# A change to a kernel

A Trainium2 kernel in raw Bass. Each change is traced through the code before it is run; then its result is given, and at the end why.

## The inputs

From the reference program:

~~~python
D_MODEL = 1024
BATCH = 1
SEQ = 256
DEPTH = 2
CHUNK = 64
N_MEM = 256
N_BRANCH = 5
BRANCH_WIDTH = D_MODEL // 2
N_HEADS = 4
HEAD_DIM = BRANCH_WIDTH // N_HEADS
SB_BLOCK = 128
GMLP_BLOCK = 128
GM_GROUPS = 4
CONV_WIDTH = 4
ROPE_BASE = 10000.0
EPS = 1e-6
_first_inputs = first_inputs
_narrow_inputs = first_inputs
XA_HEADS = 4
XA_HD = D_MODEL // XA_HEADS
W_A = D_MODEL
H_A = 8
HD_A = W_A // H_A
CONV_A = 4
C_RG = 8.0
W_B = D_MODEL // 2
POOL_WINDOWS = (2, 4, 8, 16)
G_B = len(POOL_WINDOWS)
HD_B = W_B // G_B
IN_AB = 2 * W_A + W_B
OUT_AB = W_A + W_B
CONV_C = 31
D_FF = 3 * D_MODEL
CONV_F = 3
N_EVEN = (DEPTH + 1) // 2
N_ODD = DEPTH // 2
_drawn_inputs = setup_inputs
def setup_inputs(seed=0):
    out = dict(first_inputs(seed))
    for name, value in second_inputs(seed + 1).items():
        if name != "x":
            out[name + "_2"] = value
    return out
def setup_inputs(seed=0):
    import zlib
    import numpy as np
    out = dict(_drawn_inputs(seed))
    spreads = {}
    factors = {'ab_norm_2': 6.898,
     'a_conv_b_2': 4.79,
     'a_gate_x_b_2': 8.0,
     'a_gate_a_b_2': 8.0,
     'b_group_b_2': 8.0,
     'c_norm_2': 25.709,
     'c_b_pw1_2': 47.451,
     'c_dw_b_2': 36.162,
     'c_ln_g_2': 33.012,
     'c_ln_b_2': 64.0,
     'c_b_pw2_2': 52.904,
     'xa_norm_2': 8.0,
     'xa_mem_norm_2': 8.0,
     'f_norm_2': 4.029,
     'f_dw_b_2': 8.0,
     'final_norm_2': 7.738}
    for name, (base, spread) in spreads.items():
        noise = np.random.default_rng([zlib.crc32(name.encode()), seed]).standard_normal(out[name].shape)
        drawn = base * np.exp(spread * noise) if base else spread * noise
        out[name] = jnp.asarray(drawn.astype(out[name].dtype))
    for name, factor in factors.items():
        out[name] = (out[name] * factor).astype(out[name].dtype)
    return out
~~~

## The kernel

This version passes the check below. Parts that the changes do not touch are left out, as marked.

~~~python
import concourse.bass as bass
import numpy as np
from concourse import mybir
from contextlib import ExitStack
F32 = mybir.dt.float32
F32R = mybir.dt.float32r
I32 = mybir.dt.int32
ACT = mybir.ActivationFunctionType
ALU = mybir.AluOpType
AX = mybir.AxisListType
P = 128
S, D = 256, 1024
NT, KD = S // P, D // P
DEPTH = 2
W = D // 2
H, HD = 4, P
# ... lines 17 to 33 left out
C_ID, C_TRI, C_LKM, C_NB, C_MLN, C_GMM = 0, 128, 256, 640, 1024, 1152
C_DEC, C_INV, C_ONE = 1280, 2304, 2368
# ... lines 36 to 41 left out
    for at, inner, valid, other in ((C_LKM, -1.0, 0.0, -1.0), (C_NB, 0.0, -BIG, 0.0)):
# ... lines 43 to 49 left out
        at = C_DEC + 2 * P * h
# ... lines 51 to 58 left out
class Count:
# ... lines 60 to 66 left out
    def enter(self, stage, restart=False):
        self.now[0] = stage
        if restart:
            self.n = 0
# ... lines 71 to 82 left out
    def at(self, name, stage=None):
        if self.known is None:
            return 1
        return self.known[stage or self.stage, name]
    def has(self, name):
        return self.known is not None and (self.stage, name) in self.known
def build(nc, A, out, known):
    kn = known or [None] * 4
    now = [None]
    PC, SC, VC, GC = (Count(kn[i], now) for i in range(4))
    ctx = ExitStack()
    with ctx:
        def sb(name, shape, dt=F32):
            return ctx.enter_context(nc.sbuf_tensor(name, shape, dt))
        def sem(name):
            return ctx.enter_context(nc.semaphore(name))
        xs = sb("x_tokens", [P, NT, D])
        h_hi = sb("h_hi", [P, KD, S], F32R)
        h_lo = sb("h_lo", [P, KD, S], F32R)
        memT = sb("mem_features", [P, KD, S])
        raw = sb("weights_raw", [P, RAW, 1024])
        w_hi = sb("weights_hi", [P, SPLIT, 1024], F32R)
        w_lo = sb("weights_lo", [P, SPLIT, 1024], F32R)
        arena = sb("arena", [P, 24, 1024])
# ... lines 107 to 112 stand in the diff
        trig = sb("cos_sin", [P, 2, NT, 64])
        pos_i = sb("positions_int", [P, NT], I32)
        pos_f = sb("positions_float", [P, NT])
        bif = sb("gate_biases", [H, 2])
# ... lines 117 to 123 left out
        pe_done, act_done, vec_done, pool_done = (sem(n) for n in ("pe_done", "act_done", "vec_done", "pool_done"))
        raw_full = [sem(f"raw{i}_full") for i in range(RAW)]
        raw_free = [sem(f"raw{i}_free") for i in range(RAW)]
        hi_done = [sem(f"split{i}_hi_done") for i in range(SPLIT)]
        split_full = [sem(f"split{i}_full") for i in range(SPLIT)]
# ... lines 129 to 134 stand in the diff
        def tok(i):
            return arena[:, i, :].rearrange("p (t n) -> p t n", t=NT)
        def tok4(i):
            return arena[:, i, :].rearrange("p (t h n) -> p t h n", t=NT, h=H)
        def feat(i, n=1):
            return sec(i, n).rearrange("p (j s) -> p j s", s=S)
        def con(at, n=P):
            return cst[:, at:at + n]
        ident, ones = con(C_ID), con(C_ONE)
        def two(*names):
            return [(n, i) for n in names for i in range(2)]
        def four(*names):
            return [(n, i) for n in names for i in range(4)]
        GATES = lambda b: two(f"yT{b}") + four(f"gate{b}", f"up{b}")
        ORDER = {
            "pro": four("memT"),
            "L": ([("cols", 0)] + four("hT") + two("sbq", "sbk", "sbv", "sbz", "mk", "mv") + four("sbs")
                  + two("mlq", "mlk") + four("sbw") + two("mlv", "mlo", "mlz") + [("mlif", 0)]
                  + two("sby") + [("mlifT", 0)] + two( "rtq", "rtk", "rtv", "rtz") + [("mle", 0)] + four("mld", "mls")
                  + two("gmu", "gmv") + [("mln", 0)] + two("mly", "gmz") + two("rqT", "rkT") + four("rts")
# ... lines 155 to 166 stand in the diff
        PLACE, BEFORE = {}, {}
        for stage, order in ORDER.items():
            last = {}
# ... lines 170 to 183 left out
        def bank(C, name, i=0):
            return ps[PLACE[C.stage, name, i]]
        def halves(b):
# ... lines 187 to 217 left out
        def rest_units():
            got = []
            def add(split, units):
                got.extend((split, u) for u in units)
# ... lines 222 to 231 stand in the diff
                    if j < 6:
                        square(True, "f_w_up_2", l, j, 6 + j)
                    if j:
                        add(False, singles(dn[:, 4 * j - 4:4 * j, :]))
            def head_weights(name):
                return A[name][0].rearrange("h i j -> i h j")
            square(True, "ab_w_in_2", 0, 2, 3)
            add(False, [head_weights("a_gate_a_w_2"), head_weights("a_gate_x_w_2")])
            square(True, "ab_w_in_2", 0, 0, 1, 4)
# ... lines 241 to 249 stand in the diff
            return got
        KINDS = [sp_ for sp_, _ in layer_units(0)]
# ... lines 252 to 270 left out
        class Units:
            def __init__(self):
                self.l, self.plan = None, RPLAN
            def enter(self, l, plan):
                self.l, self.plan = l, plan
                self.splits = [u for u in plan if u[2] is not None]
# ... lines 277 to 288 left out
        def _(sp):
            sp.dma_start(cst[:, :], A["constants"]).then_inc(const_in, 16)
            sp.dma_start(xs[:, :, :], A["x"][0].rearrange("(t p) d -> p t d", p=P)).then_inc(x_in, 16)
            def load(src, r, l, before):
                kind, n = before
# ... lines 294 to 297 left out
                if l is not None:
                    sp.sem_inc(spare, 1)
                k, m = src.shape[1], src.shape[2]
                dst = raw[:, r, 0:k * m].rearrange("p (k m) -> p k m", k=k)
                if m < 64:
                    with nc.allow_non_contiguous_dma(reason="eight gate columns"):
                        sp.dma_start(dst, src).then_inc(raw_full[r], 16)
                else:
                    sp.dma_start(dst, src).then_inc(raw_full[r], 16)
# ... lines 307 to 316 left out
        def _(pool):
            GC.enter("pro")
            def link(ins, *names):
                ins.then_inc(pool_done, GC(*names))
                pool.wait_ge(pool_done, GC.n)
            def mem_gain(col, dst, c):
                for k in range(KD):
# ... lines 324 to 364 stand in the diff
            at = 0
            for name in ("ab_norm_2", "a_conv_w_2", "a_conv_b_2", "a_gate_x_b_2", "a_gate_a_b_2", "a_lambda_2",
                         "b_group_b_2", "b_scale_2"):
                ap = A[name][0]
# ... lines 369 to 377 left out
            dw = A["c_dw_w_2"][0].rearrange("k (r c) -> (k r) c", c=P)
            put(2, 0, dw[0:124, :])
            put(3, 0, dw[124:248, :])
            for l in range(DEPTH):
                at = 0
                for name in ("xa_norm_2", "xa_mem_norm_2", "f_norm_2", "f_dw_w_2", "f_dw_b_2"):
                    ap = A[name][l]
                    ap = ap.rearrange("k (r c) -> (k r) c", c=P) if len(ap.shape) == 2 else ap.rearrange(r128, c=P)
                    put(4 + l, at, ap)
                    at += ap.shape[0]
# ... lines 388 to 405 stand in the diff
                ins.then_inc(act_done, SC(*names))
                act.wait_ge(act_done, SC.n)
            units = Units()
            def emit(r, use, q, _):
                act.wait_ge(raw_full[r], units.count(16 * LAYER_UNITS // RAW, 16 * use))
                act.wait_ge(split_free[q % SPLIT], units.count(LAYER_SPLIT // SPLIT, q // SPLIT + 1))
                nc.scalar.activation(w_hi[:, q % SPLIT, :], raw[:, r, :], ACT.Copy).then_inc(hi_done[q % SPLIT], 1)
            split = splitter(act, SC, units, emit)
            def filled(name, i=0):
                split(PC.split_at((name, i)), AHEAD, PC.unit_at((name, i)))
                act.wait_ge(pe_done, PC.at((name, i)))
# ... lines 417 to 420 left out
            def copy(dst, name, i, func=ACT.Copy, *marks, view=None, **kw):
                b = filled(name, i)
                link(nc.scalar.activation(dst, (view(b) if view else b[:, :]), func, **kw), ("free", name, i), *marks)
            def rstd(name, n):
                act.wait_ge(vec_done, after_vec(name + ".ms"))
                link(nc.scalar.activation(st[:, 1, 0:n], st[:, 0, 0:n], ACT.Ln))
                link(nc.scalar.activation(st[:, 1, 0:n], st[:, 1, 0:n], ACT.Exp, scale=-0.5), name + ".rstd")
            def sums(src, name):
                for t in range(NT):
                    link(nc.scalar.activation(sec(22), src[:, t, :], ACT.Square, accum_out=st[:, 0, t:t + 1]),
                         *([name + ".ss"] if t else []))
# ... lines 432 to 437 stand in the diff
                        k = 2 * i + j
                        link(nc.scalar.activation(h_hi[:, k, :], b[:, j, :], ACT.Copy, scale=c[:, col + k:col + k + 1]),
                             *(["hT%d" % i] if j else []))
            SC.enter("pro")
            units.enter(None, [])
            act.wait_ge(mem_in, 32)
            act.wait_ge(pool_done, GC.at("eps", "pro"))
# ... lines 445 to 453 left out
            act.wait_ge(pe_done, PC.at("end"))
            act.wait_ge(vec_done, after_vec("end"))
            act.sem_inc(arrived, 1)
            act.wait_ge(arrived, 3)
            act.sem_clear(act_done)
            act.sem_clear(pe_done)
            act.sem_clear(vec_done)
            act.sem_clear(pool_done)
            act.sem_clear(arrived)
            act.sem_inc(go, 1)
            with act.Fori(0, DEPTH) as l:
# ... lines 465 to 467 left out
                act.wait_ge(go, l + 1)
                act.sem_inc(spare, 1)
# ... lines 470 to 536 left out
                def head_norm(name):
                    act.wait_ge(vec_done, after_vec(name + ".cen"))
                    act.wait_ge(pool_done, GC.at("mloz"))
# ... lines 540 to 563 left out
                def gates(b):
# ... lines 565 to 569 left out
                    elif b == 0:
                        act.wait_ge(pool_done, GC.at("mloz"))
# ... lines 572 to 589 left out
                act.wait_ge(act_done, SC.n)
                act.sem_inc(arrived, 1)
            def plain_norm(col, name="h"):
                norm_T(col, cols2, name)
            assert known is None or SC.split == LAYER_SPLIT
            SC.enter("AB", True)
            SC.split = 0
            units.enter(None, RPLAN)
            act.wait_ge(go, DEPTH + 1)
            act.sem_inc(spare, 1)
# ... lines 600 to 610 stand in the diff
            plain_norm(COL_AB)
            for i in range(4):
                b = halves(filled("rec", i))
                for j in range(2):
                    ft = 2 * i + j
# ... lines 616 to 621 stand in the diff
                    for j in range(2):
# ... lines 623 to 628 stand in the diff
            for k in range(KD):
                link(nc.scalar.activation(feat(6, 2)[:, k, :], feat(6, 2)[:, k, :], ACT.Exp, scale=lam[:, 2, k:k + 1]),
# ... lines 631 to 652 stand in the diff
                    b = filled("s", h)
                    for t in range(NT):
                        link(nc.scalar.activation(pr[:, h * 512 + t * S:h * 512 + (t + 1) * S], b[:, t * S:(t + 1) * S], ACT.Exp,
                                                  scale=1.0 / 16, bias=st[:, 4, 2 * h + t:2 * h + t + 1],
# ... lines 657 to 662 left out
            def ffn(l):
                SC.enter(f"F{l}")
                act.wait_ge(vec_done, after_vec("end", f"X{l}"))
                plain_norm(COL_F[l] + 16)
                w0, b0 = COL_F[l] + 24, COL_F[l] + 96
                for j in range(6):
# ... lines 669 to 671 left out
                    for i in range(2):
                        b = halves(filled(f"g{j}", i))
                        for q in range(2):
                            f, ft = 2 * i + q, 4 * j + 2 * i + q
                            link(nc.scalar.activation(c[:, f, :], b[:, q, :], ACT.Identity, scale=cols2[:, w0 + 48 + ft:w0 + 49 + ft],
                                                      bias=cols2[:, b0 + ft:b0 + ft + 1]), f"tap{ft}")
# ... lines 678 to 684 left out
            for i in range(4):
                b = halves(filled("cb", i))
                for j in range(2):
                    ft = 2 * i + j
                    c = COL_C + 16 + ft
                    link(nc.scalar.activation(feat(0, 2)[:, ft, :], b[:, j, :], ACT.Sigmoid, bias=cols2[:, c:c + 1]),
                         *([("free", "cb", i), f"cb{i}"] if j else []))
            w0 = COL_C + 48
            for ft in range(KD):
                act.wait_ge(vec_done, after_vec(f"glu{ft}"))
# ... lines 695 to 700 stand in the diff
            link(nc.scalar.activation(sec(13)[:, 0:S], sec(13)[:, 0:S], ACT.Ln))
            link(nc.scalar.activation(sec(13)[:, 0:S], sec(13)[:, 0:S], ACT.Exp, scale=-0.5), "rstd")
            act.wait_ge(vec_done, after_vec("xhat"))
# ... lines 704 to 714 left out
        def _(dve):
            def link(ins, *names):
                ins.then_inc(vec_done, VC(*names))
                dve.wait_ge(vec_done, VC.n)
            tt, ts, stt = nc.vector.tensor_tensor, nc.vector.tensor_scalar, nc.vector.scalar_tensor_tensor
# ... lines 720 to 725 left out
            def filled(name, i=0):
                split(PC.split_at((name, i)), AHEAD, PC.unit_at((name, i)))
                dve.wait_ge(pe_done, PC.at((name, i)))
                return bank(VC, name, i)
            def after_act(name, stage=None):
                split(SC.split_at(name, stage))
                return SC.at(name, stage)
            def mean_square(name, n, width):
                dve.wait_ge(act_done, after_act(name + ".ss"))
                link(ts(st[:, 0, 0:n], st[:, 0, 0:n], 1.0 / width, EPS, ALU.mult, ALU.add), name + ".ms")
            def low_part(col, c):
                for i in range(4):
                    b = halves(filled("hT", i))
                    dve.wait_ge(act_done, after_act("hT%d" % i))
# ... lines 740 to 743 left out
            def normalise(src, dst, name, mark):
                mean_square(name, NT, D)
                dve.wait_ge(act_done, after_act(name + ".rstd"))
                for t in range(NT):
                    link(ts(dst[:, t, :], src[:, t, :], st[:, 1, t:t + 1], None, ALU.mult), *([mark] if t else []))
# ... lines 749 to 752 left out
            dve.wait_ge(mem_in, 32)
# ... lines 754 to 774 left out
            dve.wait_ge(act_done, after_act("trig"))
            link(ts(pos_f[:, :], pos_f[:, :], 1.0, None, ALU.mult), "end")
            dve.sem_inc(arrived, 1)
            with dve.Fori(0, DEPTH) as l:
# ... lines 779 to 781 left out
                dve.wait_ge(go, l + 1)
                dve.sem_inc(spare, 1)
# ... lines 784 to 786 left out
                for h in range(H):
                    e = sbr[:, h * TRI:(h + 1) * TRI]
                    b = bank(VC, "sbs", h)
                    dve.wait_ge(act_done, after_act(f"sbln{h}"))
                    link(stt(e, b[:, 0:TRI], 0.0, e, ALU.max, ALU.add))
                    link(tt(e, e, con(C_LKM, TRI), ALU.mult), f"sblk{h}")
                for n, (name, s) in enumerate((("mlq", 11), ("mlk", 12))):
                    for i in range(2):
                        b = halves(filled(name, i))
                        for j in range(2):
                            ft = 2 * i + j
                            dve.wait_ge(act_done, after_act(f"{name}.tap{ft | 1}"))
# ... lines 799 to 805 left out
                for h in range(H):
                    e = sbr[:, h * TRI:(h + 1) * TRI]
                    b = filled("sbw", h)
                    link(stt(e, b[:, 0:TRI], 0.0, con(C_NB, TRI), ALU.min, ALU.add), f"sblog{h}", ("free", "sbw", h))
                for t in range(NT):
                    b = filled("sby", t)
# ... lines 812 to 818 stand in the diff
                link(stt(gr[:, 0, :], gr[:, 0, :], 0.0, gr[:, 1, :], ALU.min, ALU.subtract))
                link(ts(gr[:, 1, :], gr[:, 0, :], 0.0, 1.0, ALU.mult, ALU.add))
# ... lines 821 to 826 left out
                for name, s, d in (("rtq", 0, 17), ("rtk", 1, 18)):
                    dve.wait_ge(act_done, after_act(name + "1"))
# ... lines 829 to 839 left out
                for h in range(H):
                    e = mlr[:, h * TRI:(h + 1) * TRI]
                    b = filled("mls", h)
                    dve.wait_ge(act_done, after_act(f"mld{h}"))
                    link(stt(e, b[:, 0:TRI], HD ** -0.5, e, ALU.mult, ALU.mult), f"mlsc{h}", ("free", "mls", h))
                dve.wait_ge(act_done, after_act("mln.abs"))
                link(tt(st[:, 2, :], st[:, 3, :], st[:, 2, :], ALU.max))
                link(nc.vector.reciprocal(st[:, 2, :], st[:, 2, :]))
                def head_norm(name, gate):
# ... lines 849 to 852 left out
                    dve.wait_ge(act_done, after_act(name + ".sq"))
                    link(nc.vector.tensor_reduce(st[:, 6, :], sec(9).rearrange("p (g n) -> p g n", g=8), AX.X, ALU.add))
                    link(ts(st[:, 0, :], st[:, 6, :], 1.0 / HD, EPS, ALU.mult, ALU.add), name + ".ms")
                    dve.wait_ge(act_done, after_act(name + ".rstd"))
# ... lines 857 to 862 left out
                dve.wait_ge(pool_done, GC.at("mloz"))
                head_norm("ml", 10)
                for t in range(NT):
                    dve.wait_ge(act_done, after_act(f"gmv{t}"))
# ... lines 867 to 876 left out
                dve.wait_ge(act_done, after_act("gm.rstd"))
                for t in range(NT):
                    link(ts(tok(20)[:, t, :], tok(20)[:, t, :], st[:, 7, 2 * t:2 * t + 1], st[:, 1, t:t + 1], ALU.subtract, ALU.mult))
                dve.wait_ge(small2_in, (l + 1) * 48)
# ... lines 881 to 888 left out
                dve.wait_ge(act_done, after_act("rtz1"))
# ... lines 890 to 900 left out
                dve.wait_ge(act_done, after_act("gmz1"))
                link(tt(sec(21), sec(21), sec(19), ALU.mult), "gmy")
                dve.wait_ge(act_done, after_act("xae3"))
                link(nc.vector.reciprocal(st[:, 5, :], st[:, 5, :]))
                mg = sec(11, 2).rearrange("p (t n) -> p t n", t=NT)
                def merge(b):
                    g = sec(8 if b % 2 == 0 else 19, 2).rearrange("p (t n) -> p t n", t=NT)
                    dve.wait_ge(act_done, after_act(f"gate{b}"))
# ... lines 909 to 928 left out
                dve.wait_ge(act_done, after_act("post.rstd"))
# ... lines 930 to 933 left out
                dve.sem_inc(arrived, 1)
            assert known is None or VC.split == LAYER_SPLIT
            VC.enter("AB", True)
            VC.split = 0
# ... lines 938 to 945 stand in the diff
            dve.wait_ge(act_done, after_act("lam.ln"))
            link(tt(lam[:, 1, :], lam[:, 1, :], lam[:, 0, :], ALU.add))
# ... lines 948 to 951 left out
            for i in range(4):
                b = halves(filled("rec", i))
                for j in range(2):
                    ft = 2 * i + j
                    dve.wait_ge(act_done, after_act(f"rec.tap{ft | 1}"))
                    for d in range(1, 4):
                        c = COL_AB + 8 + 8 * (3 - d) + ft
# ... lines 959 to 964 stand in the diff
            link(ts(sec(10, 2), sec(8, 2), 1.0, None, ALU.add))
            link(nc.vector.reciprocal(sec(10, 2), sec(10, 2)))
            link(stt(sec(8, 2), sec(8, 2), 2.0, sec(10, 2), ALU.mult, ALU.mult), "mult2")
            dve.wait_ge(act_done, after_act("mult"))
# ... lines 969 to 972 left out
            dve.wait_ge(act_done, after_act("gate"))
            link(tt(sec(10, 2), sec(10, 2), sec(0, 2), ALU.mult), "ya")
            dve.wait_ge(act_done, after_act("pu"))
            src = feat(12)
            for d in range(4):
# ... lines 978 to 984 left out
                src = dst
# ... lines 986 to 1002 left out
            def cross(l):
# ... lines 1004 to 1011 left out
                for h in range(H):
                    dve.wait_ge(act_done, after_act(f"e{h}"))
# ... lines 1014 to 1018 left out
            def ffn(l):
# ... lines 1020 to 1022 left out
                w0 = COL_F[l] + 24
                for j in range(6):
                    c = feat(6 + j % 2)
                    for i in range(2):
                        b = halves(filled(f"g{j}", i))
                        for q in range(2):
                            f, ft = 2 * i + q, 4 * j + 2 * i + q
                            dve.wait_ge(act_done, after_act(f"tap{ft | 1}"))
# ... lines 1031 to 1035 left out
                    dve.wait_ge(act_done, after_act(f"gelu{j}"))
# ... lines 1037 to 1046 left out
            for i in range(4):
                b = halves(filled("ca", i))
                dve.wait_ge(act_done, after_act(f"cb{i}"))
                for j in range(2):
                    ft = 2 * i + j
# ... lines 1052 to 1064 stand in the diff
            link(tt(feat(6, 2), feat(4, 2), bc, ALU.subtract), "cen")
            b = filled("var", 0)
            link(ts(sec(13)[:, 0:S], b[:, 0:S], 1.0 / D, EPS, ALU.mult, ALU.add), ("free", "var", 0), "var")
            dve.wait_ge(act_done, after_act("rstd"))
# ... lines 1069 to 1077 left out
        def _(pe):
# ... lines 1079 to 1082 left out
            def begin(name, i=0):
                before = BEFORE[PC.stage, name, i]
                if before is not None:
                    key = ("free", *before)
                    if SC.has(key):
                        pe.wait_ge(act_done, SC.at(key))
# ... lines 1089 to 1093 left out
            def end(ins, name, i=0):
                ins.then_inc(pe_done, PC((name, i)))
            def give_back():
                while owed:
                    free, n = owed.pop(0)
                    pe.wait_ge(pe_done, n)
                    pe.sem_inc(free, 1)
# ... lines 1101 to 1149 left out
            def project(kind, name, src=None, i0=0):
                (proj_T if kind == "T" else proj_F)(name, src, i0)
# ... lines 1152 to 1167 left out
            def turn(name, i, src, cols_per=2):
                b = halves(begin(name, i))
                for j in range(2):
                    for t in range(NT):
                        ins = nc.tensor.transpose(b[:, j, t * P:(t + 1) * P], src[:, t, (2 * i + j) * P:(2 * i + j + 1) * P], ident)
                end(ins, name, i)
# ... lines 1174 to 1180 left out
            pe.wait_ge(vec_done, VC.at("mem.n"))
# ... lines 1182 to 1184 left out
            for free in raw_free + split_free:
                pe.sem_inc(free, 1)
            pe.wait_ge(pe_done, PC.n)
            PC.marks["pro", "end"] = PC.n
            pe.sem_inc(arrived, 1)
            with pe.Fori(0, DEPTH) as l:
                PC.enter("L", True)
                PC.split = PC.unit = 0
# ... lines 1193 to 1199 stand in the diff
                norm_T()
                project("F", "sbq")
                project("F", "sbk")
                project("T", "sbv")
                project("T", "sbz")
                pe.wait_ge(pool_done, GC.at("mTg"))
                mTg = feat(15, 2)
# ... lines 1207 to 1248 left out
                pe.wait_ge(act_done, SC.at("sbw3"))
                for t in range(NT):
                    mix("sby", t, sbr, tok(2))
                pe.wait_ge(act_done, SC.at("mlif"))
# ... lines 1253 to 1273 left out
                pe.wait_ge(act_done, SC.at("mlk"))
# ... lines 1275 to 1294 left out
                pe.wait_ge(act_done, SC.at("rkT1"))
# ... lines 1296 to 1309 left out
                pe.wait_ge(act_done, SC.at("xaq1"))
# ... lines 1311 to 1322 left out
                def gates(b_, ready):
# ... lines 1324 to 1328 left out
                    pe.wait_ge(act_done, SC.at(f"yT{b_}"))
                    wide(f"up{b_}", feat(23), 0, 1)
                gates(0, "y01")
                for h in range(H):
                    pe.wait_ge(act_done, SC.at(f"xae{h}"))
# ... lines 1334 to 1340 left out
                pe.wait_ge(act_done, SC.at("xap3"))
# ... lines 1342 to 1355 left out
                pe.wait_ge(act_done, SC.at("mgT"))
# ... lines 1357 to 1359 left out
                pe.wait_ge(pe_done, PC.n)
                pe.sem_inc(arrived, 1)
# ... lines 1362 to 1368 left out
            pe.wait_ge(go, DEPTH + 1)
            pe.sem_inc(spare, 1)
            pe.wait_ge(rows2_in, ROWS2)
            for i, tiles in enumerate(([(0, 80, 0), (1, 48, COL_C), (2, 124, COL_C + 48), (3, 124, COL_C + 172), (4, 120, COL_F[0])],
# ... lines 1373 to 1386 stand in the diff
                for i in range(4):
                    pe.wait_ge(vec_done, VC.at(f"xr{i}"))
                    b = halves(begin(name, i))
# ... lines 1390 to 1404 left out
            owed.append((free, PC.n))
            pe.wait_ge(vec_done, VC.at("yb1"))
# ... lines 1407 to 1423 stand in the diff
                        for d in range(2):
                            ins = mm(b[:, t, :], q[:, 2 * h + d, t * P:(t + 1) * P], k[:, 2 * h + d, :], start=d == 0, stop=d == 1)
                    end(ins, "s", h)
                for h in range(H):
                    pe.wait_ge(vec_done, VC.at(f"pn{h}"))
                    b = halves(begin("p", h))
                    for m in range(2):
                        for t in range(NT):
# ... lines 1432 to 1438 stand in the diff
                    for d in range(2):
                        for m in range(2):
# ... lines 1441 to 1444 left out
                pe.wait_ge(act_done, SC.at("oT"))
# ... lines 1446 to 1462 left out
            PC.enter("C")
            norm_T()
# ... lines 1465 to 1470 stand in the diff
                ins = mm(b[:, 0:S], ones, feat(4, 2)[:, k, :], start=k == 0, stop=k == KD - 1)
            end(ins, "mu", 0)
            pe.wait_ge(act_done, SC.at("sq"))
# ... lines 1474 to 1477 left out
            pe.wait_ge(act_done, SC.at("silu"))
# ... lines 1479 to 1485 left out
COL_AB, COL_C, COL_F = 0, 80, (376, 496)
ROWS2 = 25 * 16
# ... lines 1488 to 1493 left out
def kernel(**inputs):
# ... lines 1495 to 1501 left out
    known, before = None, ()
    while known != before:
        before = known
        nc = _bacc.Bacc("TRN2", target_bir_lowering=False, num_devices=1)
        A = {n: nc.dram_tensor(f"in_{n}_dram", arrays[f"in_{n}_dram"].shape,
# ... lines 1507 to 1512 left out
~~~

## The check

Each version is built for the chip and then run in the instruction-level simulator with its race detector on. The run must end, and the outputs must be finite and agree with the reference within bounds. A version can fail by a data race, a semaphore race, a deadlock, NaN or inf, wrong values, a read of memory that it has not written, or a refusal by the build. The simulator fills memory that was never written with NaN and refuses most reads of bytes that still belong to an earlier tile. The race detector takes semaphore waits and drains, with what follows from them, as order. Queue order serves between TensorE's matmuls and transposes, except in the row-tile case below; on another engine it does not order a compute instruction's write after an earlier compute instruction's read, whatever the distance. It also counts as data races, when nothing orders them, two engines on one PSUM bank and 32-partition quadrant, reads included; two matmuls from different row tiles of one tiling mode into one bank and quadrant; and two Pool instructions in which different Q7 cores both read or both write the same 16 partitions, the cores being counted from each operand's start partition. A wait on an engine's compute instruction covers its earlier compute instructions. Most reads of SBUF or PSUM bytes last written under another tensor's name are refused, padding included.

## Change 1, to the kernel above

~~~diff
--- before.py
+++ after.py
@@ -107,6 +107,7 @@
         cst = sb("constants_sb", [P, C_ALL])
         wsT = sb("spatial_weights", [P, 4, P])
         rows = sb("vector_rows", [P, P])
+        rows2 = sb("vector_rows_2", [P, 6 * P])
         cols = sb("vector_columns", [P, 52])
         cols2 = sb("vector_columns_2", [P, 616])
         brow = sb("row_vectors", [P, 2048])
@@ -129,6 +130,7 @@
         split_free = [sem(f"split{i}_free") for i in range(SPLIT)]
         const_in, x_in, mem_in, small_in = sem("const_in"), sem("x_in"), sem("mem_in"), sem("small_in")
         small2_in, rows2_in, out_done = sem("small2_in"), sem("rows2_in"), sem("out_done")
+        rows_in = sem("rows_in")
         arrived, go, spare = sem("layer_arrived"), sem("layer_go"), sem("spare")
         def sec(i, n=1):
             return arena[:, i:i + n, :].rearrange("p a n -> p (a n)")
@@ -155,12 +157,12 @@
                   + [("wsT", 0)] + two("xaq", "xaz", "rty") + four("xas") + two("gmy")
                   + GATES(0) + four("xap") + GATES(1) + two("xay") + GATES(2) + GATES(3) + GATES(4)
                   + four("mgT", "o")),
-            "AB": ([("cols2", i) for i in range(2)] + four("memT", "hT") + four("rec", "ga", "gx") + four("gate")
+            "AB": ([("cols2", i) for i in range(2)] + four("hT", "rec", "memT", "ga", "gx", "gate")
                    + two("pu", "pl") + four("o")),
-            "C": four("hT", "cb", "ca") + two("mu", "var") + four("o"),
+            "C": four("hT", "cb", "ca", "k", "v") + two("mu", "var") + four("o"),
         }
         for s in range(DEPTH):
-            ORDER[f"X{s}"] = four("hT", "q", "k", "v", "s", "p", "oT", "o")
+            ORDER[f"X{s}"] = (four("k", "v") if s == 0 else []) + four("hT", "q", "s", "p", "oT", "o")
             ORDER[f"F{s}"] = (four("hT") + [("o", i) for i in range(4)]
                               + [g for j in range(6) for g in two(f"g{j}", f"u{j}")])
         HELD = {"sbw": "sbs"}
@@ -222,10 +224,12 @@
             def square(split, name, l, *cols):
                 for c in cols:
                     add(split, pairs(half(kmaj(A[name][l]), c)))
+            def memory_units(l):
+                for name in ("xa_wk_2", "xa_wv_2"):
+                    square(False, name, l, 0, 1)
             def cross_units(l):
                 square(True, "xa_wq_2", l, 0, 1)
-                for name in ("xa_wk_2", "xa_wv_2", "xa_wo_2"):
-                    square(False, name, l, 0, 1)
+                square(False, "xa_wo_2", l, 0, 1)
             def ffn_units(l):
                 dn = kmaj(A["f_w_down_2"][l])
                 for j in range(7):
@@ -241,9 +245,11 @@
             add(False, [head_weights("b_group_w_2")])
             for j in range(3):
                 add(False, singles(kmaj(A["ab_w_out_2"][0])[:, 4 * j:4 * j + 4, :]))
+            memory_units(0)
             cross_units(0)
             ffn_units(0)
             square(True, "c_w_pw1_2", 0, 2, 3, 0, 1)
+            memory_units(1)
             square(False, "c_w_pw2_2", 0, 0, 1)
             cross_units(1)
             ffn_units(1)
@@ -324,41 +330,19 @@
                     ins = nc.gpsimd.tensor_scalar(dst[:, k, :], memT[:, k, :], c[:, col + k:col + k + 1], None, ALU.mult)
                 ins.then_inc(pool_done, GC("mTg"))
             nc.gpsimd.memset(epsc[:, :], EPS).then_inc(pool_done, GC("eps"))
-            pool.dma_start(arena[:, 0:2, :], A["mem"][0].rearrange("(t p) d -> p t d", p=P)).then_inc(mem_in, 16)
-            with nc.allow_non_contiguous_dma(reason="one position per partition"):
-                pool.dma_start(pos_i[:, :], A["positions"][0].rearrange("(t p) -> p t", p=P)).then_inc(mem_in, 16)
-            with pool.Fori(0, DEPTH) as l:
-                GC.enter("L", True)
-                r128 = "(r c) -> r c"
-                pool.wait_ge(go, l + 1)
-                pool.sem_inc(spare, 1)
+            r128 = "(r c) -> r c"
+            def load_rows(l):
                 for src, r0, n in ((A["norm_pre"][l].rearrange(r128, c=P), 0, 8),
                                    (A["mem_norm"][l].rearrange(r128, c=P), 8, 8),
                                    (A["conv_q"][l].rearrange("k (r c) -> (k r) c", c=P), 16, 16),
                                    (A["conv_k"][l].rearrange("k (r c) -> (k r) c", c=P), 32, 16),
                                    (A["gm_bs"][l], 48, 4)):
-                    pool.dma_start(rows[r0:r0 + n, :], src).then_inc(small_in, 16)
-                for n, name in enumerate(("b_igate", "b_fgate")):
-                    with nc.allow_non_contiguous_dma(reason="one bias per partition"):
-                        pool.dma_start(bif[:, n:n + 1], A[name][l].rearrange("(h a) -> h a", a=1)).then_inc(small_in, 16)
-                for name, o, n in (("norm_post", 0, D), ("gm_ln_g", D, W), ("gm_ln_b", D + W, W)):
-                    pool.dma_start(brow[:, o:o + n], A[name][l].rearrange("(a n) -> a n", a=1).to_broadcast([P, n])).then_inc(small2_in, 16)
-                pool.wait_ge(act_done, SC.at("cols"))
-                mem_gain(8, feat(15, 2), cols)
-                pool.wait_ge(act_done, SC.at("mlz"))
-                nc.gpsimd.tensor_tensor(sec(10), sec(10), sec(9), ALU.mult).then_inc(pool_done, GC("mloz"))
-                pool.wait_ge(pool_done, GC.n)
-                pool.sem_inc(arrived, 1)
-                pool.wait_ge(arrived, (l + 1) * 4)
-                pool.sem_inc(spare, 1)
-                for s in (pe_done, act_done, vec_done, pool_done):
-                    pool.sem_clear(s)
-                pool.sem_inc(go, 1)
-            GC.enter("AB", True)
-            pool.wait_ge(go, DEPTH + 1)
-            pool.sem_inc(spare, 1)
-            R = lambda t: arena[:, 20, t * P:(t + 1) * P]
-            r128 = "(r c) -> r c"
+                    pool.dma_start(rows[r0:r0 + n, :], src).then_inc(rows_in, 16)
+            pool.dma_start(arena[:, 0:2, :], A["mem"][0].rearrange("(t p) d -> p t d", p=P)).then_inc(mem_in, 16)
+            with nc.allow_non_contiguous_dma(reason="one position per partition"):
+                pool.dma_start(pos_i[:, :], A["positions"][0].rearrange("(t p) -> p t", p=P)).then_inc(mem_in, 16)
+            load_rows(0)
+            R = lambda t: rows2[:, t * P:(t + 1) * P]
             todo = []
             def put(t, r, ap):
                 todo.append((R(t)[r:r + ap.shape[0], :], ap))
@@ -388,18 +372,44 @@
                 assert at == 120
             for dst, src in todo:
                 pool.dma_start(dst, src).then_inc(rows2_in, 16)
-            pool.dma_start(arena[:, 0:2, :], A["mem_2"][0].rearrange("(t p) d -> p t d", p=P)).then_inc(mem_in, 16)
+            assert len(todo) * 16 == ROWS2
+            with pool.Fori(0, DEPTH) as l:
+                GC.enter("L", True)
+                pool.wait_ge(go, l + 1)
+                pool.sem_inc(spare, 1)
+                for n, name in enumerate(("b_igate", "b_fgate")):
+                    with nc.allow_non_contiguous_dma(reason="one bias per partition"):
+                        pool.dma_start(bif[:, n:n + 1], A[name][l].rearrange("(h a) -> h a", a=1)).then_inc(small_in, 16)
+                for name, o, n in (("norm_post", 0, D), ("gm_ln_g", D, W), ("gm_ln_b", D + W, W)):
+                    pool.dma_start(brow[:, o:o + n], A[name][l].rearrange("(a n) -> a n", a=1).to_broadcast([P, n])).then_inc(small2_in, 16)
+                pool.wait_ge(act_done, SC.at("cols"))
+                load_rows(DEPTH - 1)
+                mem_gain(8, feat(15, 2), cols)
+                pool.wait_ge(act_done, SC.at("mlz"))
+                nc.gpsimd.tensor_tensor(sec(10), sec(10), sec(9), ALU.mult).then_inc(pool_done, GC("mloz"))
+                pool.wait_ge(pool_done, GC.n)
+                pool.sem_inc(arrived, 1)
+                pool.wait_ge(arrived, (l + 1) * 4)
+                pool.sem_inc(spare, 1)
+                for s in (pe_done, act_done, vec_done, pool_done):
+                    pool.sem_clear(s)
+                pool.sem_inc(go, 1)
+            GC.enter("AB", True)
+            pool.wait_ge(go, DEPTH + 1)
+            pool.sem_inc(spare, 1)
+            pool.dma_start(arena[:, 18:20, :], A["mem_2"][0].rearrange("(t p) d -> p t d", p=P)).then_inc(mem_in, 16)
             pool.dma_start(brow[:, 0:D], A["c_b_pw2_2"].to_broadcast([P, D])).then_inc(mem_in, 16)
             pool.dma_start(brow[:, D:2 * D], A["final_norm_2"].rearrange("(a d) -> a d", a=1).to_broadcast([P, D]))\
                 .then_inc(mem_in, 16)
             pool.dma_start(sec(17), A["windows"]).then_inc(mem_in, 16)
-            assert len(todo) * 16 == ROWS2
             for l in range(DEPTH):
                 GC.enter(f"X{l}")
-                pool.wait_ge(vec_done, VC.at("end", "AB" if l == 0 else "C"))
-                pool.wait_ge(act_done, SC.at("end", "AB" if l == 0 else "C"))
-                pool.wait_ge(pe_done, PC.at("end", "AB" if l == 0 else "C"))
-                mem_gain(COL_F[l] + 8, feat(12, 2), cols2)
+                if l == 0:
+                    pool.wait_ge(vec_done, VC.at("mem.n", "AB"))
+                    pool.wait_ge(act_done, SC.at("memT", "AB"))
+                else:
+                    pool.wait_ge(pe_done, PC.at("end", "X0"))
+                mem_gain(COL_F[l] + 8, feat(18, 2), cols2)
         @block.scalar
         def _(act):
             def link(ins, *names):
@@ -432,6 +442,8 @@
             def norm_T(col, c, name="h"):
                 sums(xs, name)
                 rstd(name, NT)
+                gains(col, c)
+            def gains(col, c):
                 for i in range(4):
                     b = halves(filled("hT", i))
                     for j in range(2):
@@ -600,11 +612,6 @@
             for i, (c, n) in enumerate(((0, COL_F[1]), (COL_F[1], 120))):
                 b = filled("cols2", i)
                 link(nc.scalar.activation(cols2[:, c:c + n], b[:, 0:n], ACT.Copy), ("free", "cols2", i), f"cols2{i}")
-            act.wait_ge(mem_in, 6 * 16)
-            sums(arena[:, 0:2, :], "mem")
-            rstd("mem", NT)
-            for i in range(4):
-                copy(memT[:, 2 * i:2 * i + 2, :], "memT", i, ACT.Copy, *(["memT"] if i == 3 else []), view=halves)
             link(nc.scalar.activation(lam[:, 0, :], cols2[:, COL_AB + 64:COL_AB + 72], ACT.Abs))
             link(nc.scalar.activation(lam[:, 0, :], lam[:, 0, :], ACT.Exp, scale=-1.0))
             link(nc.scalar.activation(lam[:, 0, :], lam[:, 0, :], ACT.Ln, bias=1.0), "lam.ln")
@@ -616,6 +623,11 @@
                     link(nc.scalar.activation(feat(2, 2)[:, ft, :], b[:, j, :], ACT.Identity,
                                               scale=cols2[:, COL_AB + 8 + 24 + ft:COL_AB + 8 + 25 + ft],
                                               bias=cols2[:, COL_AB + 40 + ft:COL_AB + 41 + ft]), f"rec.tap{ft}")
+            act.wait_ge(mem_in, 6 * 16)
+            sums(arena[:, 18:20, :], "mem")
+            rstd("mem", NT)
+            for i in range(4):
+                copy(memT[:, 2 * i:2 * i + 2, :], "memT", i, ACT.Copy, *(["memT"] if i == 3 else []), view=halves)
             for name, s, c in (("ga", 6, COL_AB + 56), ("gx", 4, COL_AB + 48)):
                 for i in range(4):
                     b = halves(filled(name, i))
@@ -623,6 +635,8 @@
                         ft = 2 * i + j
                         link(nc.scalar.activation(feat(s, 2)[:, ft, :], b[:, j, :], ACT.Sigmoid, bias=cols2[:, c + ft:c + ft + 1]),
                              *([("free", name, i), f"{name}{i}"] if j else []))
+            for i in range(4):
+                copy(feat(0, 2)[:, 2 * i:2 * i + 2, :], "gate", i, ACT.Gelu_apprx_tanh, *(["gate"] if i == 3 else []), view=halves)
             act.wait_ge(vec_done, after_vec("lam"))
             for k in range(KD):
                 link(nc.scalar.activation(feat(8, 2)[:, k, :], feat(6, 2)[:, k, :], ACT.Tanh, scale=lam[:, 3, k:k + 1]))
@@ -631,22 +645,28 @@
                      *(["a"] if k == KD - 1 else []))
             act.wait_ge(vec_done, after_vec("mult2"))
             link(nc.scalar.activation(sec(8, 2), sec(8, 2), ACT.Sqrt), "mult")
-            for i in range(4):
-                copy(feat(0, 2)[:, 2 * i:2 * i + 2, :], "gate", i, ACT.Gelu_apprx_tanh, *(["gate"] if i == 3 else []), view=halves)
             for i in range(2):
                 copy(feat(12)[:, 2 * i:2 * i + 2, :], "pu", i, ACT.Copy, *(["pu"] if i else []), view=halves)
             link(nc.scalar.activation(epsc[:, :], epsc[:, :], ACT.Copy), "end")
+            def keys_values():
+                for i in range(4):
+                    copy(feat(14, 2)[:, 2 * i:2 * i + 2, :], "k", i, ACT.Copy, view=halves)
+                v = sec(16, 2).rearrange("p (t n) -> p t n", t=NT)
+                for i in range(4):
+                    n, t = divmod(i, 2)
+                    copy(v[:, t, n * 512:(n + 1) * 512], "v", i, ACT.Copy)
             def cross(l):
                 SC.enter(f"X{l}")
                 act.wait_ge(vec_done, after_vec("end", "AB" if l == 0 else "C"))
-                plain_norm(COL_F[l])
-                for name, s in (("q", 0), ("k", 2)):
-                    for i in range(4):
-                        copy(feat(s, 2)[:, 2 * i:2 * i + 2, :], name, i, ACT.Copy, *([name] if i == 3 else []), view=halves)
-                v = sec(4, 2).rearrange("p (t n) -> p t n", t=NT)
+                if l == 0:
+                    sums(xs, "h")
+                    rstd("h", NT)
+                    keys_values()
+                    gains(COL_F[l], cols2)
+                else:
+                    plain_norm(COL_F[l])
                 for i in range(4):
-                    n, t = divmod(i, 2)
-                    copy(v[:, t, n * 512:(n + 1) * 512], "v", i, ACT.Copy, *(["v"] if i == 3 else []))
+                    copy(feat(0, 2)[:, 2 * i:2 * i + 2, :], "q", i, ACT.Copy, *(["q"] if i == 3 else []), view=halves)
                 pr = sec(6, 2)
                 for h in range(H):
                     act.wait_ge(vec_done, after_vec(f"max{h}"))
@@ -695,6 +715,7 @@
                 link(nc.scalar.activation(feat(4, 2)[:, ft, :], feat(2, 2)[:, ft, :], ACT.Identity,
                                           scale=cols2[:, w0 + 240 + ft:w0 + 241 + ft], bias=cols2[:, COL_C + 24 + ft:COL_C + 25 + ft]),
                      f"tap{ft}")
+            keys_values()
             act.wait_ge(vec_done, after_vec("cen"))
             link(nc.scalar.activation(sec(8, 2), sec(6, 2), ACT.Square), "sq")
             act.wait_ge(vec_done, after_vec("var"))
@@ -812,7 +833,7 @@
                     dve.wait_ge(act_done, after_act(f"sbz{t}"))
                     link(tt(tok(3)[:, t, :], b[:, :], tok(3)[:, t, :], ALU.mult), ("free", "sby", t), f"y0{t}")
                 b = filled("mlifT")
-                dve.wait_ge(small_in, (l + 1) * (7 * 16))
+                dve.wait_ge(small_in, (l + 1) * (2 * 16))
                 link(ts(gr[:, 0, :], b[0:H, S:2 * S], bif[:, 1:2], None, ALU.add), "mlf")
                 link(ts(gr[:, 2, :], b[0:H, 0:S], bif[:, 0:1], None, ALU.add), ("free", "mlifT", 0))
                 dve.wait_ge(act_done, after_act("mlf.ln"))
@@ -938,8 +959,6 @@
             units.enter(None, RPLAN)
             dve.wait_ge(go, DEPTH + 1)
             dve.sem_inc(spare, 1)
-            dve.wait_ge(mem_in, 6 * 16)
-            normalise(arena[:, 0:2, :], arena[:, 2:4, :], "mem", "mem.n")
             lc = cols2[:, COL_AB + 64:COL_AB + 72]
             dve.wait_ge(act_done, after_act("cols20"))
             link(ts(lam[:, 1, :], lc, -1.0, 0.0, ALU.mult, ALU.max))
@@ -959,6 +978,8 @@
                         y = feat(2, 2)[:, ft, d:S]
                         link(stt(y, b[:, j, 0:S - d], cols2[:, c:c + 1], y, ALU.mult, ALU.add),
                              *([("free", "rec", i), f"xr{i}"] if d == 3 and j == 1 else []))
+            dve.wait_ge(mem_in, 6 * 16)
+            normalise(arena[:, 18:20, :], arena[:, 20:22, :], "mem", "mem.n")
             dve.wait_ge(act_done, after_act("gx3"))
             link(tt(sec(4, 2), sec(4, 2), sec(2, 2), ALU.mult))
             dve.wait_ge(act_done, after_act("a"))
@@ -1052,13 +1073,16 @@
                     link(stt(feat(2, 2)[:, ft, :], b[:, j, :], cols2[:, COL_C + 8 + ft:COL_C + 9 + ft], feat(0, 2)[:, ft, :],
                              ALU.add, ALU.mult), f"glu{ft}", *([("free", "ca", i)] if j else []))
             w0 = COL_C + 48
-            for ft in range(KD):
-                dve.wait_ge(act_done, after_act(f"tap{ft}"))
+            for pair in range(KD // 2):
+                dve.wait_ge(act_done, after_act(f"tap{2 * pair + 1}"))
                 for d in range(1, 31):
-                    c = w0 + 8 * (30 - d) + ft
-                    y = feat(4, 2)[:, ft, d:S]
-                    link(stt(y, feat(2, 2)[:, ft, 0:S - d], cols2[:, c:c + 1], y, ALU.mult, ALU.add),
-                         *([f"dw{ft}"] if d == 30 else []))
+                    for ft in (2 * pair, 2 * pair + 1):
+                        c = w0 + 8 * (30 - d) + ft
+                        y = feat(4, 2)[:, ft, d:S]
+                        stt(y, feat(2, 2)[:, ft, 0:S - d], cols2[:, c:c + 1], y, ALU.mult, ALU.add)\
+                            .then_inc(vec_done, VC(*([f"dw{ft}"] if d == 30 else [])))
+                        dve.wait_ge(vec_done, VC.n - 1)
+            dve.wait_ge(vec_done, VC.n)
             b = filled("mu", 0)
             link(ts(sec(13)[:, 0:S], b[:, 0:S], 1.0 / D, None, ALU.mult), ("free", "mu", 0))
             bc = sec(13)[:, 0:S].unsqueeze(1).to_broadcast([P, KD, S])
@@ -1193,7 +1217,7 @@
                 units.enter(l, LPLAN)
                 pe.wait_ge(go, l + 1)
                 pe.sem_inc(spare, 1)
-                pe.wait_ge(small_in, (l + 1) * (7 * 16))
+                pe.wait_ge(rows_in, (l + 1) * (5 * 16))
                 pe.sem_inc(spare, 1)
                 b = begin("cols")
                 end(nc.tensor.transpose(b[:, 0:52], rows[0:52, :], ident[0:52, 0:52]), "cols")
@@ -1373,14 +1397,14 @@
                                        [(5, 120, 0)])):
                 b = begin("cols2", i)
                 for t_, n, c in tiles:
-                    ins = nc.tensor.transpose(b[:, c:c + n], arena[0:n, 20, t_ * P:(t_ + 1) * P], ident[0:n, 0:n])
+                    ins = nc.tensor.transpose(b[:, c:c + n], rows2[0:n, t_ * P:(t_ + 1) * P], ident[0:n, 0:n])
                 end(ins, "cols2", i)
-            pe.wait_ge(vec_done, VC.at("mem.n"))
-            for i in range(4):
-                turn("memT", i, arena[:, 2:4, :])
             norm_T()
             project("F", "rec", i0=0)
             project("F", "rec", i0=2)
+            pe.wait_ge(vec_done, VC.at("mem.n"))
+            for i in range(4):
+                turn("memT", i, arena[:, 20:22, :])
             for name in ("ga", "gx"):
                 (w,), free = unit(8, P)
                 give_back()
@@ -1407,17 +1431,20 @@
             for j, src in enumerate((feat(10), feat(11), feat(15))):
                 wide("o", src, j, 3)
             finish()
+            def keys_values(l):
+                pe.wait_ge(pool_done, GC.at("mTg", f"X{l}"))
+                for kind, name in ("F", "k"), ("T", "v"):
+                    for i0 in (0, 2):
+                        project(kind, name, feat(18, 2), i0)
             def cross(l):
                 PC.enter(f"X{l}")
+                if l == 0:
+                    keys_values(0)
                 norm_T()
                 project("F", "q", i0=0)
                 project("F", "q", i0=2)
-                pe.wait_ge(pool_done, GC.at("mTg"))
-                for kind, name in ("F", "k"), ("T", "v"):
-                    for i0 in (0, 2):
-                        project(kind, name, feat(12, 2), i0)
-                q, k = feat(0, 2), feat(2, 2)
-                pe.wait_ge(act_done, SC.at("k"))
+                q, k = feat(0, 2), feat(14, 2)
+                pe.wait_ge(act_done, SC.at("q"))
                 for h in range(H):
                     b = halves(begin("s", h))
                     for t in range(NT):
@@ -1432,7 +1459,7 @@
                             o = h * 512 + t * S + m * P
                             ins = nc.tensor.transpose(b[:, m, t * P:(t + 1) * P], sec(6, 2)[:, o:o + P], ident)
                     end(ins, "p", h)
-                v = sec(4, 2).rearrange("p (t n) -> p t n", t=NT)
+                v = sec(16, 2).rearrange("p (t n) -> p t n", t=NT)
                 for h in range(H):
                     pe.wait_ge(act_done, SC.at(f"pT{h}"))
                     b = halves(begin("oT", h))
@@ -1465,6 +1492,7 @@
             for name in ("cb", "ca"):
                 for i0 in (0, 2):
                     project("F", name, i0=i0)
+            keys_values(1)
             b = begin("mu", 0)
             for k in range(KD):
                 pe.wait_ge(vec_done, VC.at(f"dw{k}"))
~~~

### Trace

1. Hunks in order.
 - `rows2` [P, 768] is added: 3 KiB per partition.
 - Semaphore `rows_in` is added.
 - ORDER: AB puts `memT` after `rec`; C gains `k`, `v` after `ca`; X0 begins with `k`, `v`, while X1 has neither.
 - Units: `memory_units(l)` carries wk, wv, before `cross_units(0)` and between `c_w_pw1_2` and `c_w_pw2_2`.
 - Pool: row loads for layer 0 and all of `rows2` go before the loop. `load_rows(DEPTH - 1)` runs in the loop after `cols`. `mem_2` goes to sections 18:20. Gained memory goes to `feat(18, 2)` under new waits.
 - Act: `gains` is split out. Memory norm follows `rec`, the gate gelu moves up, and `keys_values` writes k to 14,15 and v to 16,17.
 - DVE: `small_in` count is 32 per layer, memory norm moves, and depthwise taps are interleaved in pairs.
 - PE: `rows_in` wait, `rows2` transposes, `memT` turns after `rec`, and `keys_values(0)` at the start of X0, `keys_values(1)` in C.

2. Space. The rise is 6*128*4 = 3072 bytes. RAW, SPLIT and several tensors stand in left-out lines, so no total can be formed.

3. `rows` and `rows_in`. Can a reload overwrite rows still being read? Five DMAs give 80. At l=0 PE waits for 80, transposes, and act copies and marks `cols`. Pool issues the second five after that wait. At l=1 PE waits for 160, and the third five (the same layer 1 data) follow l=1's `cols`. No wait can be met by increments of the third set. Every overwrite follows its readers through `pe_done`, then `act_done`.

4. Other counts. `bif` has two DMAs, so 32 per layer agrees with `(l + 1) * (2 * 16)`. `mem_in` is 32 before the loop plus four DMAs, 96 = `6 * 16`. `rows2_in` keeps 25 DMAs against ROWS2 = 400, and the assert remains. Transposes read exactly the heights 80, 48, 124, 124, 120, 120, under the name `rows2` that the DMAs write.

5. Memory norm in AB. DMA into 18:20 is issued after `go` reaches DEPTH+1, so the layers are finished. Act and DVE each wait for 96. Act sums set `mem.ss`, DVE sets `mem.ms`, act sets `mem.rstd`, and DVE writes 20:22 and marks `mem.n`; PE waits on that before `turn`. DVE reaches the norm after the `rec` taps, which act issues before its memory sums. PE issues `rec` before waiting for `mem.n`. No cycle appears. `lam` now starts from `cols20`, which is still waited for.

6. First `mem_gain`. It writes 18,19 over raw memory. DVE's reads end by `mem.n`, and act's sums come before `memT`. Pool waits for both, and `memT` also covers `cols2` and the memT tensor. The second waits for `PC.at("end", "X0")`, after the X0 projections that read 18,19. Whether X0 marks `end` on PE, and whether F0 or C touch 18,19, is in left-out lines.

7. Gate moved up. Act writes `feat(0, 2)` after `gx`; PE issues `ga`, `gx`, then gate, and ORDER agrees. DVE reads `sec(0, 2)` only after `gate`. Whether left-out DVE lines use sections 0,1 earlier is not printed.

8. Depthwise pairs. Ops alternate ft=0, ft=1. After issuing op n, DVE waits for n-1; op n+1 touches the same row as n-1, which has completed. Trips: op1 (ft0,d1), op2 (ft1,d1) then wait 1, op3 (ft0,d2) depends on op1, complete. The middle trip d=15 has the same distance of two. The last pair ends with `dve.wait_ge(vec_done, VC.n)`. The Trainium skill's VectorE page warns that program order alone leaves a same-engine read-after-write unsafe; here each dependent pair has its wait.

9. C stage. PE order is hT, cb, ca, k, v, mu, var, o, the same as ORDER. Unit order is 2,3,0,1 of pw1, memory, pw2. Act drains k and v after the taps. `mu` depends on DVE's `dw`, which needs only those taps. No wait loop. k and v here have earlier tenants within the stage (`hT`, `cb`, `ca`), so `begin` has a `free` key to wait on.

10. X0 on PE. Formerly the first PSUM user was `hT`. The former sequence was `norm_T()`, whose transposes need normalised x; DVE forms that only after its AB work. Now `if l == 0: keys_values(0)` comes before `norm_T()`. Its wait is `pool_done` at X0's `mTg`. What is behind it? Pool's l=0 branch waits only for `mem.n` and `memT` in AB. Both precede `ga`, `gx` and the AB output. The removed waits were `VC.at("end", "AB")`, `SC.at("end", "AB")` and `PC.at("end", "AB")`.

11. Does `begin` close it? It uses `BEFORE[PC.stage, name, i]`, and `last = {}` is set inside the loop over stages. `SC.has(key)` looks up `(self.stage, name)`, so only the current stage's marks. For the first tenants of X0, namely k0..k3 and v0..v3, there is no earlier tenant in the stage. That indicates None and no wait on the bank. The body of the placement is partly left out, but a map emptied at each stage cannot name AB's `o` tiles.

12. Which banks? AB lists 2+4+4+4+4+4+4+2+2+4 = 34 tiles. With eight banks taken in turn, o0..o3 lie at positions 30..33, banks 6,7,0,1. k0..k3 would take 0..3 and v0..v3 4..7, so all eight are covered whatever the starting bank. Thus k0 can write bank 0 while DVE is adding o2 from it, and k1 bank 1 with o3. The exact rotation is hidden, but eight new tiles before any `hT` reach the output banks under any rotation of eight.

13. Could act or the weights order it? Act waits for `after_vec("end", "AB")` only before draining k; that does not hold PE's write. `raw_full` tells that weights landed, not that DVE read PSUM. `finish()` is called after the AB output and its body is not printed; no printed line shows it waiting on `vec_done`. The Trainium skill's PSUM page says TensorE writing a bank and quadrant while VectorE reads it is a collision, not arbitrated. A start matmul would also overwrite the unread sum.

14. SBUF destinations of X0 keys. Act writes 14..17 after AB's DVE end and after k is filled, which follows PE's read of `feat(15)`; windows in 17 are finished by then. These are ordered. Left-out lines decide the normalised-x region.

15. Ranking. Everything new is closed by printed waits except the PE writes of `k`/`v` at the start of X0 against DVE's reads of AB's `o` banks. The detector looks for order, so it would report this on any schedule unless `finish()` holds PE. Forecast: a data race on a PSUM bank at the AB to X0 boundary.

Verdict before the run: it fails with a data race (chance of passing: 24 in 100).

### Result

The version failed with a data race.

~~~text
PsumBankConflict: PSUM bank conflict (core 0): PE WRITE(bank0) and the earlier DVE READ(bank0) both use PSUM bank 0, partitions 0-31, and nothing orders them: the earlier instruction is DVE instruction #728 and engine PE is only synchronized with DVE instructions through #725.
Prior Instruction I-5059 : DVE TensorTensor wait:S[pe_done]>=33 out=[dt.float32@x_tokens_set+512:[[2048, 128], [1, 512]]] in=[dt.float32@bank0_set:[[512, 128], [1, 512]], dt.float32@x_tokens_set+512:[[2048, 128], [1, 512]]] op=AluOpType.add  update:S[vec_done]++1
Current Instruction I-9780 :  PE Matmult out=[dt.float32@bank0_set:[[512, 128], [1, 256]]] in=[dt.float32@arena_set+18432:[[24576, 128], [1, 256]], dt.float32@weights_raw_set:[[5120, 128], [1, 128]]] start_tensor_calc=True stop_tensor_calc=False tile_size=(128, 128) tile_position=(0, 0) 
~~~

## Trying a fix

Steps 10 to 12 found this fault. PE's Matmult I-9780, reading arena section 18, is k0 of X0; DVE #728, adding bank 0 into `x_tokens`, is AB's o2. PE has ordered only DVE #725. PE needs DVE's AB `end` before `keys_values(0)`, its first bank use.

~~~diff
--- before.py
+++ after.py
@@ -1440,4 +1440,5 @@
                 PC.enter(f"X{l}")
                 if l == 0:
+                    pe.wait_ge(vec_done, VC.at("end", "AB"))
                     keys_values(0)
                 norm_T()
~~~

DVE's `end` in AB, which act already awaits before squaring `xs`, likely follows the last output add, so all eight banks are clear before k0. PE has issued every AB output by then, so the wait closes no printed cycle, and it adds no increment or space. The keys still precede `norm_T()`. The remaining risk is a fault hidden behind this one: sections 14 to 19 in left-out lines of F0 and C, or splitting of weights. Chance of passing: 77 in 100.

The patched version passed the check.

The run confirms that PE's wait on DVE's AB `end` closes the reported conflict and that no hidden fault appears in the simulator; the patched version was not run on a chip. It cures the fault. "PE needs DVE's AB `end`" is more than k0 needs: the add of o2 would do for k0, while k1, by the rotation in step 12, needs the add of o3. Given up is the overlap of the X0 key and value matmuls with AB's last adds. That `end` follows the last add is a guess at left-out lines.

## Why change 1 failed

The check text gives the rule: two engines on one PSUM bank and quadrant need an order, reads included. Before the change, Pool's waits on AB's `end` stood behind `mTg`, and `norm_T()` came first on PE; its waits are left out.

A chip could be harmed too, if the two accesses overlap in time: the skill's PSUM page says such an overlap raises `PSUM_COLLISION` and spoils reads.

The trace in hindsight. Steps 10 to 12 decided the case and hold: the removed `end` waits, no wait from `begin` for first tenants, and k0 against o2. Step 15 says too much with "Everything new is closed by printed waits": steps 2, 6, 7 and 14 had left points to lines that are not printed.

Steps 11 and 12 rested on placement code of which the per-stage `last = {}` is printed but the rotation is not, and step 13 left `finish()` open. The message settles these for the reported pair. The pass of the patched version agrees with the closings in steps 3 to 9 and 14 as far as the simulator sees, including the doubt in step 6 over sections 18 and 19, though no run tested those hunks alone.

To carry over. When work is hoisted to the front of a stage and its waits are narrowed to its input data, check that the first tiles of the new stage still wait for the last readers of the same PSUM banks in the stage before, above all where the bank bookkeeping covers one stage only.
